# Reordering the Vector engine's work per step in the layer-B attention loop (projection results, softmax slot, head normalisation, weight splitting)

A Trainium2 kernel in raw Bass, reviewed for correctness before it was run.

## The reference

~~~python
import math
import jax, jax.numpy as jnp
from jax import lax
import numpy as np
D_MODEL = 1024
BATCH = 1
SEQ = 512
DEPTH = 2
PLE_DIM = 256
N_A = DEPTH // 2
N_B = DEPTH - N_A
SB_HEAD_DIM = 64
SB_HEADS = D_MODEL // SB_HEAD_DIM
SB_WIDTH = SB_HEADS * SB_HEAD_DIM
DIFF_QK_DIM = 64
DIFF_V_DIM = 2 * DIFF_QK_DIM
DIFF_HEADS = D_MODEL // DIFF_V_DIM
DIFF_QK_WIDTH = DIFF_HEADS * DIFF_QK_DIM
DIFF_WIDTH = DIFF_HEADS * DIFF_V_DIM
N_BUCKETS = 32
MAX_DISTANCE = 128
BLOCK_Q = 128
EPS = 1e-6
NEG_INF = -1e30
kernel_name = "yoco_stickbreak_diffattn_hybrid"
def rmsnorm(x, g):
    xf = x.astype(jnp.float32)
    y = xf * lax.rsqrt(jnp.mean(xf * xf, axis=-1, keepdims=True) + EPS)
    return (y * g.astype(jnp.float32)).astype(x.dtype)
def t5_bucket(dist):
    n = jnp.maximum(dist, 0)
    max_exact = N_BUCKETS // 2
    nf = jnp.maximum(n, 1).astype(jnp.float32)
    large = max_exact + (jnp.log(nf / max_exact) / math.log(MAX_DISTANCE / max_exact)
                         * (N_BUCKETS - max_exact)).astype(jnp.int32)
    large = jnp.minimum(large, N_BUCKETS - 1)
    return jnp.where(n < max_exact, n, large)
def to_blocks(a):
    b, s, h, d = a.shape
    return a.reshape(b, s // BLOCK_Q, BLOCK_Q, h, d).transpose(1, 0, 2, 3, 4)
def from_blocks(a):
    nb, b, tq, h, d = a.shape
    return a.transpose(1, 0, 2, 3, 4).reshape(b, nb * tq, h, d)
def stick_breaking_attention(q, k, v):
    s_len = k.shape[1]
    scale = 1.0 / math.sqrt(q.shape[-1])
    key_pos = jnp.arange(s_len)
    def block(args):
        qb, t0 = args
        z = jnp.einsum('bqhd,bkhd->bhqk', qb, k) * scale
        q_pos = t0 + jnp.arange(BLOCK_Q)
        past = key_pos[None, :] < q_pos[:, None]
        log_1m = jnp.where(past, jax.nn.log_sigmoid(-z), 0.0)
        rev = lax.cumsum(log_1m, axis=3, reverse=True)
        after = jnp.concatenate([rev[..., 1:], jnp.zeros_like(rev[..., :1])], axis=-1)
        w = jnp.where(past, jnp.exp(jax.nn.log_sigmoid(z) + after), 0.0)
        return jnp.einsum('bhqk,bkhd->bqhd', w, v)
    nb = s_len // BLOCK_Q
    t0s = jnp.arange(nb, dtype=jnp.int32) * BLOCK_Q
    return from_blocks(lax.map(block, (to_blocks(q), t0s)))
def differential_attention(q1, q2, k1, k2, v, lam, rel_bias):
    s_len = k1.shape[1]
    scale = 1.0 / math.sqrt(q1.shape[-1])
    key_pos = jnp.arange(s_len)
    table = rel_bias.astype(jnp.float32)
    def block(args):
        q1b, q2b, t0 = args
        q_pos = t0 + jnp.arange(BLOCK_Q)
        dist = q_pos[:, None] - key_pos[None, :]
        causal = dist >= 0
        bias = jnp.transpose(table[t5_bucket(dist)], (2, 0, 1))
        s1 = jnp.einsum('bqhd,bkhd->bhqk', q1b, k1) * scale + bias
        s2 = jnp.einsum('bqhd,bkhd->bhqk', q2b, k2) * scale + bias
        a1 = jax.nn.softmax(jnp.where(causal, s1, NEG_INF), axis=-1)
        a2 = jax.nn.softmax(jnp.where(causal, s2, NEG_INF), axis=-1)
        return jnp.einsum('bhqk,bkhe->bqhe', a1 - lam * a2, v)
    nb = s_len // BLOCK_Q
    t0s = jnp.arange(nb, dtype=jnp.int32) * BLOCK_Q
    return from_blocks(lax.map(block, (to_blocks(q1), to_blocks(q2), t0s)))
def setup_inputs(seed: int = 0) -> dict:
    key = jax.random.key(seed)
    ks = jax.random.split(key, 18)
    def nrm(k, shape, scale):
        return jax.random.normal(k, shape, jnp.float32) * scale
    def gain(k, shape):
        return 1.0 + 0.02 * jax.random.normal(k, shape, jnp.float32)
    fan = D_MODEL ** -0.5
    return {
        "x": nrm(ks[0], (BATCH, SEQ, D_MODEL), 1.0),
        "p": nrm(ks[1], (DEPTH, BATCH, SEQ, PLE_DIM), 1.0),
        "attn_norm": gain(ks[2], (DEPTH, D_MODEL)),
        "w_in_a": nrm(ks[3], (N_A, D_MODEL, 4 * SB_WIDTH), fan),
        "w_out_a": nrm(ks[4], (N_A, SB_WIDTH, D_MODEL), SB_WIDTH ** -0.5),
        "kv_norm": gain(ks[5], (D_MODEL,)),
        "w_kv": nrm(ks[6], (D_MODEL, 2 * DIFF_QK_WIDTH + DIFF_WIDTH), fan),
        "w_q_b": nrm(ks[7], (N_B, D_MODEL, 2 * DIFF_QK_WIDTH + DIFF_WIDTH), fan),
        "diff_lambda": nrm(ks[8], (N_B, 4, DIFF_QK_DIM), 0.1),
        "diff_subln": gain(ks[9], (N_B, DIFF_V_DIM)),
        "w_out_b": nrm(ks[10], (N_B, DIFF_WIDTH, D_MODEL), DIFF_WIDTH ** -0.5),
        "rel_bias": nrm(ks[11], (N_BUCKETS, DIFF_HEADS), 0.5),
        "ple_norm": gain(ks[12], (DEPTH, D_MODEL)),
        "w_ple_proj": nrm(ks[13], (DEPTH, PLE_DIM, D_MODEL), PLE_DIM ** -0.5),
        "w_ple_gate": nrm(ks[14], (DEPTH, D_MODEL, D_MODEL), fan),
        "final_norm": gain(ks[15], (D_MODEL,)),
    }
def reference(x, p, attn_norm, w_in_a, w_out_a, kv_norm, w_kv, w_q_b, diff_lambda, diff_subln,
              w_out_b, rel_bias, ple_norm, w_ple_proj, w_ple_gate, final_norm):
    b, s, _ = x.shape
    h = x
    shared_k1 = shared_k2 = shared_v = None
    for i in range(DEPTH):
        if i < N_A:
            hn = rmsnorm(h, attn_norm[i])
            proj = hn @ w_in_a[i]
            q, k, v, g = jnp.split(proj, 4, axis=-1)
            q, k, v = (t.reshape(b, s, SB_HEADS, SB_HEAD_DIM).astype(jnp.float32) for t in (q, k, v))
            o = stick_breaking_attention(q, k, v).reshape(b, s, SB_WIDTH).astype(h.dtype)
            h = h + (o * jax.nn.silu(g)) @ w_out_a[i]
        else:
            j = i - N_A
            if i == N_A:
                kv = rmsnorm(h, kv_norm) @ w_kv
                k1, k2, vv = jnp.split(kv, [DIFF_QK_WIDTH, 2 * DIFF_QK_WIDTH], axis=-1)
                shared_k1 = k1.reshape(b, s, DIFF_HEADS, DIFF_QK_DIM).astype(jnp.float32)
                shared_k2 = k2.reshape(b, s, DIFF_HEADS, DIFF_QK_DIM).astype(jnp.float32)
                shared_v = vv.reshape(b, s, DIFF_HEADS, DIFF_V_DIM).astype(jnp.float32)
            hn = rmsnorm(h, attn_norm[i])
            qg = hn @ w_q_b[j]
            q1, q2, g = jnp.split(qg, [DIFF_QK_WIDTH, 2 * DIFF_QK_WIDTH], axis=-1)
            q1 = q1.reshape(b, s, DIFF_HEADS, DIFF_QK_DIM).astype(jnp.float32)
            q2 = q2.reshape(b, s, DIFF_HEADS, DIFF_QK_DIM).astype(jnp.float32)
            lam_init = 0.8 - 0.6 * math.exp(-0.3 * i)
            lp = diff_lambda[j].astype(jnp.float32)
            lam = jnp.exp(jnp.sum(lp[0] * lp[1])) - jnp.exp(jnp.sum(lp[2] * lp[3])) + lam_init
            o = differential_attention(q1, q2, shared_k1, shared_k2, shared_v, lam, rel_bias)
            o = rmsnorm(o, diff_subln[j]) * (1.0 - lam_init)
            o = o.reshape(b, s, DIFF_WIDTH).astype(h.dtype)
            h = h + (o * jax.nn.silu(g)) @ w_out_b[j]
        gate = jax.nn.sigmoid(rmsnorm(h, ple_norm[i]) @ w_ple_gate[i])
        h = h + gate * (p[i] @ w_ple_proj[i])
    return rmsnorm(h, final_norm)
_drawn_inputs = setup_inputs
def setup_inputs(seed=0):
    import zlib
    import numpy as np
    out = dict(_drawn_inputs(seed))
    spreads = {}
    factors = {'attn_norm': 3.943,
     'kv_norm': 6.016,
     'diff_subln': 25.184,
     'ple_norm': 41.932,
     'final_norm': 8.164}
    for name, (base, spread) in spreads.items():
        noise = np.random.default_rng([zlib.crc32(name.encode()), seed]).standard_normal(out[name].shape)
        drawn = base * np.exp(spread * noise) if base else spread * noise
        out[name] = __import__('jax').numpy.asarray(drawn.astype(out[name].dtype))
    for name, factor in factors.items():
        out[name] = (out[name] * factor).astype(out[name].dtype)
    return out
~~~

## The kernel before

This version passed the check below.

Parts that the change does not touch are left out, as marked.

~~~python
from contextlib import ExitStack
import math
import numpy as np
import concourse.bass as bass
from concourse import mybir
F32 = mybir.dt.float32
F32R = mybir.dt.float32r
ALU = mybir.AluOpType
ACT = mybir.ActivationFunctionType
AX = mybir.AxisListType
D = 1024
S = 512
NT = D // 128
DP = 256
HEADS_A = 16
HEADS_B = 8
NB = 32
EPS = 1e-6
LAM_INIT = 0.8 - 0.6 * math.exp(-0.3 * 1)
NEG = -1e30
UNIT = 1024
U_G, U_V, U_Q, U_O, U_P, U_T, U_LAYER = 0, 8, 16, 32, 40, 44, 52
R_G, R_Q, R_O, R_P, R_T, R_LAYER = 0, 8, 24, 32, 40, 48
UNITS = 2 * U_LAYER
BW = 640
GROUPS = [[(3, 0), (2, 128)], [(1, 0)], [(0, 0)]]
GCOLS = [384, 384, 512]
NGA = 3 * HEADS_A
NSB = 4 * HEADS_B
COPIES = [(6, 1024, 256), (5, 512, 512), (4, 0, 512)]
def build(nc, xT, pT, w_units, gains, subln, lamp, table, onehot, scratch, outT):
    with ExitStack() as ctx:
        def sb(name, shape, dt=F32, where=ctx):
            return where.enter_context(nc.sbuf_tensor(name, shape, dt))
        def sem(name):
            return ctx.enter_context(nc.semaphore(name))
        bank = [ctx.enter_context(nc.psum_tensor(f"bank{i}", [128, 512], F32)) for i in range(8)]
# ... lines 38 to 45 left out
        rmc = sb("rms_col", [128, 4])
        ssq = sb("ssq", [128, S])
        sq = sb("sq", [128, S])
        tmp = sb("tmp", [128, 2, S])
# ... lines 50 to 158 left out
        s_nln = sem("s_nln")
        s_nrm = sem("s_nrm")
        s_on = sem("s_on")
        s_fin = sem("s_fin")
        s_out = sem("s_out")
# ... lines 164 to 199 left out
        def _(pe):
            def mm3(out, lh, ll, rh, rl, start, stop, last=None):
                pe.matmul(out, lhsT=lh, rhs=rh, start=start, stop=False, skip_group_check=True)
                pe.matmul(out, lhsT=lh, rhs=rl, start=False, stop=False, skip_group_check=True)
# ... lines 204 to 208 left out
            def open_unit(u, slot, r):
                pe.wait_ge(s_wl, u + 1)
                if not isinstance(r, int) or r >= 2:
                    pe.wait_ge(s_read, r - 1)
            def unit(u, slot, which, r, ready=None):
                open_unit(u, slot, r)
                for k in range(NT):
                    if ready is not None:
                        pe.wait_ge(ready[0], ready[1] + k + 1)
                    last = product(slot, which, k, k == 0, k == NT - 1)
                last.then_inc(s_unit, 1)
            def stat(v):
                pe.wait_ge(s_ss, 9 * (v + 1))
                pe.matmul(bank[6][:, :], lhsT=ones[:, :], rhs=ssq[:, :], start=True, stop=True)
                for i in range(4):
                    last = pe.matmul(bank[7][:, i:i + 1], lhsT=ssq[:, 128 * i:128 * i + 128],
                                     rhs=ones[:, 0:1], start=(i == 0), stop=True, skip_group_check=True)
                last.then_inc(s_stat, 1)
# ... lines 227 to 290 left out
            def block_a(P, Pm, dense, attend):
                a0 = P * 6 - 6 if isinstance(P, int) else P * 6 + (-6)
                u0 = P * 2 + U_Q
                for l in range(6):
                    am = (Pm * 6 + l - 6) % 12
# ... lines 296 to 313 left out
            def tiles(L, U, R, which, ready):
                with pe.Fori(0, 2) as it:
                    for j in range(4):
                        unit(it * 4 + (L * U_LAYER + U + j), j, which, it * 4 + (L * R_LAYER + R + j),
                             ready if j == 0 else None)
            def out_early(L, k):
                for c in range(2):
# ... lines 321 to 348 left out
            PT = [(4, 0, 0, 2), (5, 0, 512, 1), (6, 0, 1024, 0), (5, 384, 896, 1)]
# ... lines 350 to 364 left out
            def head_b(hd):
                if hd > 0:
                    pe.wait_ge(s_on, hd)
                for j in (2, 3, 1, 0):
                    w = S - 128 * j
# ... lines 370 to 380 left out
            def block_b(P):
                for l in range(8):
# ... lines 383 to 387 left out
                    if P < 4 and l < 6:
                        for m in range(16 * l // 3, 16 * (l + 1) // 3):
                            c, k = m // 8, m % 8
                            if k == 0:
                                open_unit(U_LAYER + U_Q + 4 * P + c, c, R_LAYER + R_Q + 4 * P + c)
                            last = product(c, 0, k, k == 0, k == NT - 1)
                            if k == NT - 1:
# ... lines 395 to 403 left out
            def gate_project(L):
                v = 2 * L
                for n in range(NT):
                    unit(L * U_LAYER + U_G + n, n % 4, 0, L * R_LAYER + R_G + n,
                         (s_xl, 8 * v) if n == 0 else None)
                    if n == 0:
                        stat(v)
# ... lines 411 to 463 left out
        def _(act):
            def split_hi(u, slot, gain):
                if gain:
                    act.wait_ge(s_wg, u + (1 - U_LAYER))
                elif isinstance(u, int):
                    act.wait_ge(s_wd[slot % 2], 16 * (u // 2) + 16)
                act.wait_ge(s_unit, u - 3) if not isinstance(u, int) or u > 3 else None
                act.activation(wh[:, slot, :], wf[:, slot % 2, :], ACT.Copy).then_inc(s_wh, 1)
            def split_hi_loop(it, c, step, slot):
# ... lines 473 to 521 left out
            def slot_a(a, am, P, Pm, l, dense, attend):
# ... lines 523 to 545 left out
                if dense and l in (0, 2):
                    c = U_Q + 2 + l // 2
                    slot = (2 * Pm + 2 + l // 2) % 4
                    if isinstance(P, int):
# ... lines 550 to 563 left out
                if attend and not last:
                    act.wait_ge(s_ex, a + 1)
                    act.activation(buf, buf, ACT.Ln, bias=1.0).then_inc(s_ln, 1)
            P_it = [None]
            def block_a(P, Pm, dense, attend):
                for l in range(6):
# ... lines 570 to 613 left out
            def slot_b(a):
# ... lines 615 to 641 left out
                if a >= 9 and a % 4 == 1:
                    hd = (a - 9) // 4
                    act.wait_ge(s_nst, hd + 1)
                    if hd > 0:
                        act.wait_ge(s_og, HEADS_A + 1 + hd)
                    act.activation(ssq[:, :], bank[6][:, :], ACT.Ln, scale=1.0 / 128, bias=EPS)\
                       .then_inc(s_nln, 1)
                    act.wait_ge(s_nln, hd + 1)
                    act.activation(ssq[:, :], ssq[:, :], ACT.Exp, scale=-0.5).then_inc(s_nrm, 1)
            def load_bias(hd):
                src = scratch[hd].rearrange("p n -> (p n)")[127:127 + 128 * (BW - 1)]
                act.dma_start(bt[:, hd % 2, :], src.rearrange("(p n) -> p n", n=BW - 1)[:, 0:S])\
                   .then_inc(s_bt[hd % 2], 16)
            def dense_b(P, l):
                if P < 4:
                    if l in (0, 2, 3, 5):
                        c = (0, 2, 3, 5).index(l)
                        u = U_LAYER + U_Q + 4 * P + c + 2
                        split_hi(u, u % 4, gained(u))
                    if l in (2, 3, 5, 6):
                        c = (2, 3, 5, 6).index(l)
                        act.wait_ge(s_read, R_LAYER + R_Q + 4 * P + c + 1)
                        if P >= 2:
# ... lines 665 to 690 left out
                    split_hi(U_O + 1 + l // 2, 1 + l // 2, False)
            for a in range(NGA, NGA + 2):
                slot_a(a, a % 12, 9, 1, 0, False, True)
            split_heads(0, 6, 15)
            split_heads(0, 7, 17)
            act.wait_ge(s_ol, NT)
            act.dma_start(pstage[0][:, :, :], pT[0].rearrange("k p t -> p k t")).then_inc(s_p, 16)
            act.dma_start(oh, onehot).then_inc(s_tb, 16)
            act.wait_ge(s_tb0, 1)
            act.dma_start(tb[0:NB, :], table).then_inc(s_tb, 16)
            act.wait_ge(s_tb, 32)
            out_project(0)
            embed(0)
            embed_gate(0)
            gate_project(1)
            act.preload_act_table_set("natural_log_exp_and_others")
            for i in range(2):
                act.wait_ge(s_bout[i], 16 * (HEADS_B // 2))
            load_bias(0)
            load_bias(1)
            values(1)
            for P in range(5):
                for l in range(8):
                    slot_b(8 * P + l - 8)
                    dense_b(P, l)
                    if P == 4 and l < 5:
                        split_heads(1, l, HEADS_A + l + 2)
                    if P == 4 and l in (5, 6):
                        split_hi(U_LAYER + U_O + l - 3, l - 3, False)
                    if P == 4 and l == 7:
                        split_heads(1, 5, HEADS_A + 7)
            for a in range(NSB, NSB + 6):
                slot_b(a)
                if a == NSB + 3:
                    split_heads(1, 6, HEADS_A + 8)
            split_heads(1, 7, HEADS_A + 9)
            act.wait_ge(s_ol, 2 * NT)
            act.dma_start(pstage[1][:, :, :], pT[1].rearrange("k p t -> p k t")).then_inc(s_p, 16)
            out_project(1)
            embed(1)
            embed_gate(1)
            norm(4)
        @block.vector
        def _(dve):
            def split_lo(u, slot):
                dve.wait_ge(s_wh, u + 1)
                dve.tensor_tensor(wl[:, slot, :], wf[:, slot % 2, :], wh[:, slot, :], ALU.subtract)\
                   .then_inc(s_wl, 1)
            def clear(v):
                if v > 0:
                    dve.wait_ge(s_stat, v)
                dve.memset(ssq[:, :], 0.0).then_inc(s_ss, 1)
            def stream_lo(v, k, gain):
                src, out, hi = tile(h, k), tile(pl[v % 2], k), tile(ph[v % 2], k)
                dve.wait_ge(s_xh, k + (8 * v + 1))
                if gain is None:
                    dve.tensor_tensor(out, src, hi, ALU.subtract).then_inc(s_xl, 1)
                else:
                    dve.scalar_tensor_tensor(out, src, gain, hi, ALU.mult, ALU.subtract).then_inc(s_xl, 1)
            def add_squares(v, k):
                dve.wait_ge(s_sq, k + (8 * v + 1))
                dve.wait_ge(s_ss, k + (9 * v + 1))
                dve.tensor_tensor(ssq[:, :], ssq[:, :], sq[:, :], ALU.add).then_inc(s_ss, 1)
            def scaled(u, r, slot, t):
                dve.wait_ge(s_unit, u + 1)
                dve.tensor_tensor(tmp[:, t, :], bank[slot % 2][:, :], rms[:, :], ALU.mult).then_inc(s_read, 1)
            def gate_project(L):
                for n in range(NT):
                    u, r = L * U_LAYER + U_G + n, L * R_LAYER + R_G + n
                    split_lo(u + 2, (u + 2) % 4)
                    if n == 0:
                        dve.wait_ge(s_rms, 4 * L + 2)
                    if n >= 2:
                        dve.wait_ge(s_silu, NT * L + n - 1)
                    scaled(u, r, n, n % 2)
            def values(L):
                dve.wait_ge(s_silu, NT * (L + 1))
                with dve.Fori(0, 2) as half:
                    for j in range(4):
                        c = L * U_LAYER + U_V + j + 2
                        split_lo(half * 4 + c, (j + 2) % 4)
                    for i in range(4):
                        dst = bass.ds(half * 512 + 1024 * i, 512)
                        dve.wait_ge(s_vh, half * 4 + (8 * L + i + 1))
                        dve.scalar_tensor_tensor(pl[1][:, dst], bank[2 + i][:, :], rmc[:, i:i + 1],
                                                 ph[1][:, dst], ALU.mult, ALU.subtract).then_inc(s_vl, 1)
            def slot_a(a, am, P, Pm, l, dense, attend):
                qh, ql, kh, kl = aqk
                if dense and l in (2, 4):
                    which = l // 2 - 1
                    scaled(P * 2 + (U_Q + which), None, which, which)
                if dense and l in (3, 5):
                    which = (l - 3) // 2
                    dst, hi = (ql, kl)[which], (qh, kh)[which]
                    dve.wait_ge(s_qh, P * 2 + (which + 1))
                    dve.scalar_tensor_tensor(dst[:, Pm, :], tmp[:, which, :], (0.125, 1.0)[which],
                                             hi[:, Pm, :], ALU.mult, ALU.subtract).then_inc(s_qk, 1)
                if attend and not (isinstance(a, int) and (a < 1 or a > NGA)):
                    b = (am - 1) % 12
                    w = GCOLS[b % 3]
                    dve.wait_ge(s_lh, a)
                    dve.tensor_tensor(all_[:, b % 4, 0:w], asp[:, b % 2, 0:w], alh[:, b % 4, 0:w],
                                      ALU.subtract).then_inc(s_ll, 1)
                if attend and not (isinstance(a, int) and (a < 2 or a > NGA + 1)):
                    b = (am - 2) % 12
                    w = GCOLS[b % 3]
                    dve.wait_ge(s_we, a - 1)
                    if not (isinstance(a, int) and a < 4):
                        dve.wait_ge(s_av, a - 3)
                    dve.tensor_copy(awh[:, b % 2, 0:w], aw[:, b % 2, 0:w]).then_inc(s_ph, 1)
                    dve.wait_ge(s_ph, a - 1)
                    dve.tensor_tensor(awl[:, b % 2, 0:w], aw[:, b % 2, 0:w], awh[:, b % 2, 0:w],
                                      ALU.subtract).then_inc(s_pl, 1)
                if attend and not (isinstance(a, int) and (a < 6 or a > NGA + 3)) and (am - 6) % 3 == 0:
                    hd = ((am - 6) // 3) % 2
                    head_out(a, hd, P, l)
                if dense and l in (0, 2):
                    split_lo(P * 2 + (U_Q + 2 + l // 2), (2 * Pm + 2 + l // 2) % 4)
                if attend and not (isinstance(a, int) and a >= NGA):
                    w = GCOLS[am % 3]
                    buf = asp[:, am % 2, 0:w]
                    dve.wait_ge(s_ln, a + 1)
                    dve.scalar_tensor_tensor(buf, bank[2 + am % 4][:, 0:w], 0.0, buf, ALU.max, ALU.add)\
                       .then_inc(s_sp, 1)
            def head_out(a, hd, P, l):
                p = P - 2
                rows = slice(64 * hd, 64 * hd + 64)
                t = gp[rows, p * S:(p + 1) * S] if isinstance(p, int) else gp[rows, bass.ds(p * S, S)]
                dve.wait_ge(s_av, a - 3)
                dve.tensor_tensor(t, bank[6 + hd][rows, :], t, ALU.mult).then_inc(s_og, 1)
            def block_a(P, Pm, dense, attend):
                for l in range(6):
                    slot_a(P * 6 + (l - 6), (Pm * 6 + l - 6) % 12, P, Pm, l, dense, attend)
            def split_heads(L, p):
                dve.wait_ge(s_oh, NT * L + p + 1)
                dve.tensor_tensor(X(pl[0], p), tile(gp, p), X(ph[0], p), ALU.subtract).then_inc(s_ol, 1)
            def out_project(L):
                v = 2 * L + 1
                def body(it):
                    for j in range(4):
                        c = L * U_LAYER + U_O + j
                        k = it * 4 + j
                        if k >= 2:
                            split_lo(it * 4 + (c + 2), (j + 2) % 4)
                        dve.wait_ge(s_unit, it * 4 + (c + 1))
                        dve.tensor_tensor(tile(h, k), tile(h, k), bank[j % 2][:, :], ALU.add).then_inc(s_read, 1)
                        stream_lo(v, k, gcol(3 + L, k))
                        add_squares(v, k)
                        if L == 0:
                            b = 2 + 2 * (k % 2)
                            dve.wait_ge(s_brow, k + 1)
                            if k >= 2:
                                dve.wait_ge(s_bout[k % 2], 16 * (k // 2))
                            dve.tensor_copy(brow[k % 2][:, 0:512], bank[b][:, :]).then_inc(s_bst, 1)
                            dve.tensor_copy(brow[k % 2][:, 512:BW], bank[b + 1][:, 0:BW - 512]).then_inc(s_bst, 1)
                for it in range(2):
                    body(it)
            def embed_gate(L):
                dve.wait_ge(s_pfh, L + 1)
                dve.tensor_tensor(psplit[L][1][:, :, :], pstage[L][:, :, :], psplit[L][0][:, :, :],
                                  ALU.subtract).then_inc(s_pfl, 1)
                if L == 0:
                    for i in range(2):
                        dve.wait_ge(s_bout[i], 16 * (HEADS_B // 2))
                for n in range(4):
                    u = L * U_LAYER + U_P + n
                    split_lo(u + 2, (u + 2) % 4)
                    for nn in range(2):
                        dve.wait_ge(s_ple if nn == 0 else s_unit, 4 * L + n + 1 if nn == 0 else u + 1)
                        dve.tensor_copy(tile(gp, 2 * n + nn), bank[nn][:, :]).then_inc(s_read, 1)
                v = 2 * L + 2
                clear(v)
                dve.wait_ge(s_rms, 2 * (2 * L + 2))
                for n in range(NT):
                    u = L * U_LAYER + U_T + n
                    if u + 2 < UNITS:
                        split_lo(u + 2, (u + 2) % 4)
                    scaled(u, None, n, n % 2)
                    t = tmp[:, n % 2, :]
                    dve.wait_ge(s_sig, NT * L + n + 1)
                    dve.tensor_tensor(t, t, tile(gp, n), ALU.mult).then_inc(s_gm, 1)
                    dve.wait_ge(s_gm, NT * L + n + 1)
                    dve.tensor_tensor(tile(h, n), tile(h, n), t, ALU.add).then_inc(s_hg, 1)
                    if L == 0:
                        stream_lo(v, n, None)
                    add_squares(v, n)
            def combine(a):
                w, c = S - 128 * (a % 4), 8 * (a % 2)
                dve.wait_ge(s_e, 2 * a + 2)
                dve.reciprocal(small[:, c + 6:c + 8], small[:, c + 4:c + 6]).then_inc(s_rc, 1)
                dve.wait_ge(s_rc, a + 1)
                dve.tensor_scalar(small[:, c + 7:c + 8], small[:, c + 7:c + 8], lam[:, 3:4], None, ALU.mult)\
                   .then_inc(s_nr, 1)
                dve.tensor_scalar(e1[:, a % 4, 0:w], e1[:, a % 4, 0:w], small[:, c + 6:c + 7], None, ALU.mult)\
                   .then_inc(s_e1n, 1)
                dve.wait_ge(s_nr, a + 1)
                dve.wait_ge(s_e1n, a + 1)
                dve.scalar_tensor_tensor(e1[:, a % 4, 0:w], e2[:, a % 2, 0:w], small[:, c + 7:c + 8],
                                         e1[:, a % 4, 0:w], ALU.mult, ALU.add).then_inc(s_pr, 1)
            def slot_b(a):
                if 0 <= a < NSB:
                    hd = a // 4
                    w, c = S - 128 * (a % 4), 8 * (a % 2)
                    if a % 4 == 0:
                        dve.wait_ge(s_bt[hd % 2], 16 * (hd // 2) + 16)
                    if a >= 4:
                        dve.wait_ge(s_tr, a - 3)
                    if a >= 2:
                        dve.wait_ge(s_pr, a - 1)
                    for side, buf in enumerate((e1[:, a % 4, 0:w], e2[:, a % 2, 0:w])):
                        dve.wait_ge(s_s, 2 * a + side + 1)
                        dve.tensor_tensor_reduce(buf, bank[2 + side][:, 0:w], bt[:, hd % 2, S - w:S], 1.0, -3e38,
                                                 ALU.add, ALU.max, small[:, c + side:c + side + 1])\
                           .then_inc(s_ttr, 1)
                    dve.wait_ge(s_ttr, 2 * a + 2)
                    dve.tensor_scalar(small[:, c + 2:c + 4], small[:, c:c + 2], -1.0, None, ALU.mult)\
                       .then_inc(s_nm, 1)
                if 1 <= a < NSB + 1:
                    combine(a - 1)
                for n in range(3):
                    hd, r = divmod(a - 4 - n, 4)
                    if r == 0 and 0 <= hd < HEADS_B:
                        b, c, w = COPIES[n]
                        dve.wait_ge(s_pth, 3 * hd + n + 1)
                        dve.tensor_tensor(ptl[:, c:c + w], bank[b][:, 0:w], pth[:, c:c + w], ALU.subtract)\
                           .then_inc(s_pte, 1)
                if a >= 10 and a % 4 == 2:
                    hd = (a - 10) // 4
                    dve.wait_ge(s_nrm, hd + 1)
                    dve.tensor_tensor(ssq[:, :], bank[7][:, :], ssq[:, :], ALU.mult).then_inc(s_on, 1)
            def dense_b(P, l):
                if P < 4:
                    if l in (0, 2, 3, 5):
                        u = U_LAYER + U_Q + 4 * P + (0, 2, 3, 5).index(l) + 2
                        split_lo(u, u % 4)
                    if l in (3, 4, 6, 7):
                        c = (3, 4, 6, 7).index(l)
                        dve.wait_ge(s_qh, 2 * (HEADS_A // 2) + 4 * P + c + 1)
                        dve.scalar_tensor_tensor(bqk[c][1][:, P % 2, :], tmp[:, c % 2, :], (1.0, 0.125)[c // 2],
                                                 bqk[c][0][:, P % 2, :], ALU.mult, ALU.subtract)\
                           .then_inc(s_qk, 1)
                    if l in (2, 3, 5, 6):
                        c = (2, 3, 5, 6).index(l)
                        scaled(U_LAYER + U_Q + 4 * P + c, None, c, c % 2)
            dve.memset(tb[NB:NB + 1, :], NEG).then_inc(s_tb0, 1)
            dve.wait_ge(s_trf, 2)
            dve.tensor_scalar(neg1[:, :], ones[:, :], -1.0, None, ALU.mult).then_inc(s_one, 1)
            dve.tensor_copy(tri[:, :], trif[:, :]).then_inc(s_one, 1)
            dve.tensor_scalar(future[:, :], trif[:, :], -NEG, None, ALU.mult).then_inc(s_one, 1)
            dve.memset(small[:, 0:8], 0.0).then_inc(s_vl, 1)
            dve.memset(small[:, 8:16], 0.0).then_inc(s_og, 1)
            clear(0)
            dve.wait_ge(s_lp, 32)
            dve.tensor_tensor(lpp, lp[:, 0:4:2, :], lp[:, 1:4:2, :], ALU.mult).then_inc(s_lam, 1)
            dve.wait_ge(s_lam, 1)
            dve.tensor_reduce(lam[:, 0:2], lpp, AX.X, ALU.add).then_inc(s_lam, 1)
            dve.tensor_scalar(sub[:, :], sub[:, :], 1.0 - LAM_INIT, None, ALU.mult).then_inc(s_lam, 1)
            dve.wait_ge(s_cst, 16)
            split_lo(0, 0)
            dve.wait_ge(s_idn, 2)
            dve.tensor_copy(idr[:, :], trif[:, :]).then_inc(s_one, 1)
            for k in range(NT):
                stream_lo(0, k, gcol(0, k))
                add_squares(0, k)
            split_lo(1, 1)
            gate_project(0)
            values(0)
            block_a(0, 0, True, False)
            block_a(1, 1, True, True)
            with dve.Fori(1, 4) as it:
                block_a(it * 2, 0, True, True)
                block_a(it * 2 + 1, 1, True, True)
            for l in range(6):
                slot_a(42 + l, (42 + l) % 12, 8, 0, l, False, True)
                split_heads(0, l)
                if l in (2, 4):
                    split_lo(U_O + 1 + l // 2, 1 + l // 2)
            for a in range(NGA, NGA + 4):
                slot_a(a, a % 12, 9, 1, a - NGA, False, True)
            split_heads(0, 6)
            split_heads(0, 7)
            clear(1)
            out_project(0)
            embed_gate(0)
            gate_project(1)
            dve.wait_ge(s_lame, 1)
            dve.tensor_tensor(lam[:, 2:3], lam[:, 1:2], lam[:, 0:1], ALU.subtract).then_inc(s_lam, 1)
            dve.wait_ge(s_lam, 4)
            dve.tensor_scalar(lam[:, 3:4], lam[:, 2:3], -LAM_INIT, None, ALU.add).then_inc(s_lam, 1)
            values(1)
            dve.wait_ge(s_lam, 5)
            for P in range(5):
                for l in range(8):
                    slot_b(8 * P + l - 8)
                    dense_b(P, l)
                    if P == 4 and l < 5:
                        split_heads(1, l)
                    if P == 4 and l in (5, 6):
                        split_lo(U_LAYER + U_O + l - 3, l - 3)
                    if P == 4 and l == 7:
                        split_heads(1, 5)
            for a in range(NSB, NSB + 7):
                slot_b(a)
                if a == NSB + 3:
                    split_heads(1, 6)
            split_heads(1, 7)
            clear(3)
            out_project(1)
            embed_gate(1)
            dve.wait_ge(s_rms, 10)
            for k in range(NT):
                dve.scalar_tensor_tensor(tile(h, k), tile(h, k), gcol(5, k), rms[:, :], ALU.mult, ALU.mult)\
                   .then_inc(s_fin, 1)
        @block.gpsimd
        def _(pool):
            pool.memset(ones[:, :], 1.0).then_inc(s_trf, 1)
            pool.memset(trif[:, :], -1.0).then_inc(s_t0, 1)
            pool.wait_ge(s_t0, 1)
            pool.affine_select(out=trif[:, :], in_=trif[:, :], compare_op=ALU.is_ge, fill=0.0, base=0,
                               pattern=[[-1, 128]], channel_multiplier=1).then_inc(s_trf, 1)
            pool.wait_ge(s_one, 3)
            pool.memset(trif[:, :], 0.0).then_inc(s_idn, 1)
            pool.wait_ge(s_idn, 1)
            pool.affine_select(out=trif[:, :], in_=trif[:, :], compare_op=ALU.not_equal, fill=1.0, base=0,
                               pattern=[[-1, 128]], channel_multiplier=1).then_inc(s_idn, 1)
            def value_columns(n, slot):
                for src, dst in ((ph[1], vph), (pl[1], vpl)):
                    view = src[:, :].rearrange("p (i c) -> p i c", i=4)
                    pool.tensor_copy(dst[:, slot, :, :], view[:, :, bass.ds(n * 128, 128)]).then_inc(s_vp, 1)
            def pair_columns(P, Pm):
                if not (isinstance(P, int) and P < 2):
                    pool.wait_ge(s_av, P * 6 - 6)
                value_columns(P, Pm)
            pool.wait_ge(s_vl, 9)
            pair_columns(0, 0)
            pair_columns(1, 1)
            with pool.Fori(1, 4) as it:
                pair_columns(it * 2, 0)
                pair_columns(it * 2 + 1, 1)
            def gain(u, g, per):
                k0 = 0 if per == 128 else 2 * (u % 4)
                t = wf[:, u % 2, :].rearrange("p (k c) -> p k c", c=per)
                n = UNIT // per
                pool.wait_ge(s_wd[u % 2], 16 * (u // 2) + 16)
                col = gn[:, g * NT + k0:g * NT + k0 + n].rearrange("p (k o) -> p k o", o=1).to_broadcast([128, n, per])
                pool.tensor_tensor(t, t, col, ALU.mult).then_inc(s_wg, 1)
            def gate_head(a):
                hd = (a - 10) // 4
                pool.wait_ge(s_on, hd + 1)
                pool.tensor_tensor(tile(gp, hd), ssq[:, :], tile(gp, hd), ALU.mult).then_inc(s_og, 1)
            for n in range(U_V):
                gain(U_LAYER + U_G + n, 2, 128)
            for n in range(U_Q - U_V):
                gain(U_LAYER + U_V + n, 1, 512)
                if n < 4:
                    for m in range(2 * n, 2 * n + 2):
                        pool.wait_ge(s_silu, NT + m + 1)
                        if m == 0:
                            pool.wait_ge(s_lam, 3)
                        pool.tensor_scalar(tile(gp, m), tile(gp, m), sub[:, 0:1], None, ALU.mult).then_inc(s_silc, 1)
            q_units = [(U_LAYER + U_Q + n, 1 if n % 4 < 2 else 2) for n in range(16)]
            for n in range(2):
                gain(*q_units.pop(0), 128)
            pool.wait_ge(s_vl, 17)
            for P in range(5):
                for l in range(8):
                    a = 8 * P + l - 8
                    if P < 4 and l in (0, 2, 3, 5) and q_units:
                        gain(*q_units.pop(0), 128)
                    if a >= 10 and a % 4 == 2:
                        gate_head(a)
            for a in range(NSB, NSB + 7):
                if a % 4 == 2:
                    gate_head(a)
def bucket_rows():
    dist = 511 - np.arange(BW)
    n = np.maximum(dist, 0)
    nf = np.maximum(n, 1).astype(np.float32)
    half = NB // 2
    large = half + (np.log(nf / half) / np.float32(math.log(128 / half)) * (NB - half)).astype(np.int32)
    b = np.where(n < half, n, np.minimum(large, NB - 1))
    rows = np.zeros((NB + 1, BW), np.float32)
    for j in range(BW):
        rows[b[j] if dist[j] >= 0 else NB, j] = 1.0
    return rows
def kernel(x, p, attn_norm, w_in_a, w_out_a, kv_norm, w_kv, w_q_b, diff_lambda, diff_subln, w_out_b,
           rel_bias, ple_norm, w_ple_proj, w_ple_gate, final_norm):
    import concourse.bacc as _bacc
    from concourse.bass_utils import run_bass_kernel_spmd as _run
    def cols(w):
        k, n = w.shape
        return w.reshape(k // 128, 128, n // 128, 128).transpose(2, 1, 0, 3).reshape(n // 128, 128, -1)
    def slabs(w):
        return w.reshape(4, 2, 128, w.shape[1] // 512, 512).transpose(3, 0, 2, 1, 4).reshape(-1, 128, UNIT)
    def pairs(w):
        u = cols(w).reshape(4, 2, 128, 256).transpose(0, 2, 1, 3).reshape(4, 128, 512)
        return np.concatenate([u, np.zeros_like(u)], axis=2)
    def woven(*parts):
        return np.stack(parts, axis=1).reshape(-1, 128, UNIT)
    w_in, w_oa, w_qb, w_ob = w_in_a[0], w_out_a[0], w_q_b[0], w_out_b[0]
    units = np.concatenate([
        cols(w_in[:, 3 * D:]), slabs(w_in[:, 2 * D:3 * D]),
        woven(cols(w_in[:, :D]), cols(w_in[:, D:2 * D])),
        cols(w_oa), pairs(w_ple_proj[0]), cols(w_ple_gate[0]),
        cols(w_qb[:, D:]), slabs(w_kv[:, D:]),
        woven(cols(w_kv[:, :512]), cols(w_kv[:, 512:D]), cols(w_qb[:, :512]), cols(w_qb[:, 512:D])),
        cols(w_ob), pairs(w_ple_proj[1]), cols(w_ple_gate[1])])
    gains = np.stack([attn_norm[0], kv_norm, attn_norm[1], ple_norm[0], ple_norm[1], final_norm])
    arrays = {
        "xT": x[0].T.reshape(NT, 128, S),
        "pT": p[:, 0].transpose(0, 2, 1).reshape(2, DP // 128, 128, S),
        "w_units": units,
        "gains": gains.reshape(6, NT, 128).transpose(2, 0, 1).reshape(128, 6 * NT),
        "subln": diff_subln.reshape(128, 1),
        "lamp": np.broadcast_to(diff_lambda.reshape(1, 256), (128, 256)),
        "table": rel_bias,
        "onehot": bucket_rows(),
    }
    arrays = {f"in_{n}": np.ascontiguousarray(v) for n, v in arrays.items()}
    nc = _bacc.Bacc("TRN2", target_bir_lowering=False, num_devices=1)
    ins = [nc.dram_tensor(n, v.shape, F32, kind="ExternalInput").ap() for n, v in arrays.items()]
    scratch = nc.dram_tensor("bias_rows", (HEADS_B, 128, BW), F32, kind="Internal").ap()
    outT = nc.dram_tensor("outT", (NT, 128, S), F32, kind="ExternalOutput").ap()
    build(nc, *ins, scratch, outT)
    got = _run(nc, [arrays], core_ids=[0]).results[0]["outT"]
    return np.ascontiguousarray(got.reshape(D, S).T).reshape(1, S, D)
~~~

## The change

Each step of the layer-B loop on VectorE should first drain the finished q/k projections out of PSUM and produce their low halves, so that TensorE gets its banks back and ScalarE gets its input sooner. `dense_b` is therefore split into `results_b`, run before `slot_b`, and `weights_b`, run after it. Inside `results_b` the PSUM evacuation now precedes the low-half subtraction. The multiply that normalises a finished head moves to the front of `slot_b`, so bank 7 is released earlier.

~~~diff
--- before.py
+++ after.py
@@ -887,8 +887,12 @@
                 dve.wait_ge(s_e1n, a + 1)
                 dve.scalar_tensor_tensor(e1[:, a % 4, 0:w], e2[:, a % 2, 0:w], small[:, c + 7:c + 8],
                                          e1[:, a % 4, 0:w], ALU.mult, ALU.add).then_inc(s_pr, 1)
             def slot_b(a):
+                if a >= 10 and a % 4 == 2:
+                    hd = (a - 10) // 4
+                    dve.wait_ge(s_nrm, hd + 1)
+                    dve.tensor_tensor(ssq[:, :], bank[7][:, :], ssq[:, :], ALU.mult).then_inc(s_on, 1)
                 if 0 <= a < NSB:
                     hd = a // 4
                     w, c = S - 128 * (a % 4), 8 * (a % 2)
                     if a % 4 == 0:
@@ -913,26 +917,23 @@
                         b, c, w = COPIES[n]
                         dve.wait_ge(s_pth, 3 * hd + n + 1)
                         dve.tensor_tensor(ptl[:, c:c + w], bank[b][:, 0:w], pth[:, c:c + w], ALU.subtract)\
                            .then_inc(s_pte, 1)
-                if a >= 10 and a % 4 == 2:
-                    hd = (a - 10) // 4
-                    dve.wait_ge(s_nrm, hd + 1)
-                    dve.tensor_tensor(ssq[:, :], bank[7][:, :], ssq[:, :], ALU.mult).then_inc(s_on, 1)
-            def dense_b(P, l):
+            def results_b(P, l):
                 if P < 4:
-                    if l in (0, 2, 3, 5):
-                        u = U_LAYER + U_Q + 4 * P + (0, 2, 3, 5).index(l) + 2
-                        split_lo(u, u % 4)
+                    if l in (2, 3, 5, 6):
+                        c = (2, 3, 5, 6).index(l)
+                        scaled(U_LAYER + U_Q + 4 * P + c, None, c, c % 2)
                     if l in (3, 4, 6, 7):
                         c = (3, 4, 6, 7).index(l)
                         dve.wait_ge(s_qh, 2 * (HEADS_A // 2) + 4 * P + c + 1)
                         dve.scalar_tensor_tensor(bqk[c][1][:, P % 2, :], tmp[:, c % 2, :], (1.0, 0.125)[c // 2],
                                                  bqk[c][0][:, P % 2, :], ALU.mult, ALU.subtract)\
                            .then_inc(s_qk, 1)
-                    if l in (2, 3, 5, 6):
-                        c = (2, 3, 5, 6).index(l)
-                        scaled(U_LAYER + U_Q + 4 * P + c, None, c, c % 2)
+            def weights_b(P, l):
+                if P < 4 and l in (0, 2, 3, 5):
+                    u = U_LAYER + U_Q + 4 * P + (0, 2, 3, 5).index(l) + 2
+                    split_lo(u, u % 4)
             dve.memset(tb[NB:NB + 1, :], NEG).then_inc(s_tb0, 1)
             dve.wait_ge(s_trf, 2)
             dve.tensor_scalar(neg1[:, :], ones[:, :], -1.0, None, ALU.mult).then_inc(s_one, 1)
             dve.tensor_copy(tri[:, :], trif[:, :]).then_inc(s_one, 1)
@@ -980,10 +981,11 @@
             values(1)
             dve.wait_ge(s_lam, 5)
             for P in range(5):
                 for l in range(8):
+                    results_b(P, l)
                     slot_b(8 * P + l - 8)
-                    dense_b(P, l)
+                    weights_b(P, l)
                     if P == 4 and l < 5:
                         split_heads(1, l)
                     if P == 4 and l in (5, 6):
                         split_lo(U_LAYER + U_O + l - 3, l - 3)
~~~

## The check

The check is the build for the chip, then a run in the instruction-level simulator with its race detector on. The run must end, and the outputs must be finite and agree with the reference within bounds. The ways it can end:

A. it passes
B. a data race: two accesses to the same memory (SBUF, PSUM or DRAM) that nothing orders, a PSUM bank conflict among them
C. a semaphore race: a wait that different increments can meet, or an increment or clear that is not ordered with a wait and can change what the wait sees
D. deadlock or hang: instructions wait on each other for ever, whether the build finds the cycle, the simulator stops, or the run times out
E. NaN or inf turns up in an output or on the way
F. wrong values: finite, but they differ from the reference by more than the check allows
G. a read of memory that was never written or still holds another tile's data, or an access out of bounds
H. the build refuses the kernel: no space, an operand or instruction that the hardware rules do not allow, or a check of the builder such as low-precision accumulation
I. the chip stops the program with an error

## The review, before the run

**Counts.** `scaled` still runs c = 0..3 at l = 2, 3, 5, 6. The low halves still run at l = 3, 4, 6, 7, and `split_lo` at l = 0, 2, 3, 5. The totals and order of `s_read`, `s_qk`, `s_wl` and `s_on` are unchanged. No instruction, shape or dtype changes, so numerics, bounds and build rules are as before.

**Deadlock, projections.** TensorE's chunks are m = 0–4, 5–9, 10–15, 16–20, 21–25, 26–31 for l = 0..5. Units therefore end at l = 1, 2, 4, 5, one step before VectorE's `scaled`. Units c = 2 and 3 open at l = 3 and 4. Their weights are split at l = 0 and 2, and their banks are read at l = 2 and 3. The low half of c waits on `s_qh`, which ScalarE issues in its previous step. No cycle appears, assuming TensorE's hidden slot uses the same index a.

**Deadlock, head multiply.** It waits `s_nrm` from ScalarE slot 4hd+9, which needs the statistics matmul in bank 6. Tile 4hd+8's transposes also write bank 6, so the statistics must come earlier on TensorE. They then need nothing from VectorE slot 4hd+10. The Pool chain `s_on` → `s_og` → next Ln still closes one head later.

**PSUM banks.** Banks 0 and 1 are guarded by `s_unit` and `s_read`. Bank 7 is guarded by `pe.wait_ge(s_on, hd)`. `ssq` passes ScalarE → VectorE → Pool through `s_nrm`, `s_on` and `s_og`. These are safe.

**`tmp`, across engines.** ScalarE's read of `tmp[c%2]` is covered because the low half waits on `s_qh` before that half is rewritten.

**`tmp`, within VectorE.** This is the doubtful place. The low half of c reads `tmp[:, c % 2, :]`, and `scaled` of c+2 overwrites it. No wait names that read.

Before the change the cover was indirect. At l = 3 the order was low half c0, then `scaled` c1. The latter's `s_read` led to ScalarE's high half c1, then to `s_qh`, which low half c1 waited for at l = 4. So low half c0 was known complete before `scaled` c2 at l = 5. The same chain served c1 → c3.

Now `scaled` c1 precedes low half c0, so its `s_read` says nothing about that read. For P = 0 every a is negative and `slot_b` is empty. The VectorE stream is:

- l = 3: `scaled` c1, low c0 (reads tmp0), `split_lo` Q+4
- l = 4: low c1 (reads tmp1)
- l = 5: `scaled` c2 (writes tmp0), `split_lo` Q+5
- l = 6: `scaled` c3 (writes tmp1), low c2

The waits between low c0 and `scaled` c2 are:

- `s_wh` for Q+4, which needs unit Q+0 and a gain;
- `s_qh` for c1, which follows `s_read` of c1, issued before low c0;
- `s_unit` for Q+2, which needs the l = 0 split and `s_read` of c0.

None descends from low c0 or from anything after it. `s_qk` is not waited on here by VectorE. The pair c1 → c3 is bare in the same way. From P = 1 on, `dve.wait_ge(s_ttr, 2 * a + 2)` in `slot_b` restores an order.

Only VectorE's issue order remains. On silicon a write after an earlier read is probably harmless; the Trainium skill's VectorE page warns of stale same-engine reads after writes, not of this direction. The check, however, is a race detector.

The kernel itself hints at what the detector wants. `if a >= 2: dve.wait_ge(s_pr, a - 1)` is VectorE waiting on VectorE. It protects `e2[:, a % 2, 0:w]`, read by `combine(a-2)`, from the next write. That is a pure write-after-read on one engine. Every other VectorE reuse found in the visible code has a semaphore path. Values should stay right, so a failure would be a reported race on `tmp`. The remaining doubt is whether the detector accepts issue order for a write after a read.

Least trusted: `results_b`, with `scaled` placed before the low half, in P = 0.

A 0.34, B 0.55, C 0.02, D 0.06, E 0.005, F 0.01, G 0.005, H 0.005, I 0.005

Forecast: B

## The result

The version failed with a data race.

~~~text
RaceCondition: Single-core race (core 0)
WRITE(tmp) without proper synchronization with prior op READ(tmp) which is DVE instruction #475, but this WRITE is only synchronized with DVE instructions through #474.
Prior Instruction I-5718 : DVE TensorScalarPtr wait:S[s_qh]>=17 out=[dt.float32r@b_k1l_set:[[1024, 128], [1, 512]]] in=[dt.float32@tmp_set:[[1024, 128], [1, 512]], 1, dt.float32r@b_k1h_set:[[1024, 128], [1, 512]]] op0=AluOpType.mult reverse0=False op1=AluOpType.subtract reverse1=False apply_transpose=False is_tensor_scalar_addr=False is_scalar_tensor_tensor=True is_tensor_tensor_scan=False negate_second_output=False  update:S[s_qk]++1
Current Instruction I-5724 : DVE TensorTensor wait:S[s_unit]>=71 out=[dt.float32@tmp_set:[[1024, 128], [1, 512]]] in=[dt.float32@bank0_set:[[512, 128], [1, 512]], dt.float32@rms_set:[[512, 128], [1, 512]]] op=AluOpType.mult  update:S[s_read]++1
~~~

## The repair

A later version passed the same check. Against the failing version:

~~~diff
--- before.py
+++ after.py
@@ -916,18 +916,20 @@
                     if r == 0 and 0 <= hd < HEADS_B:
                         b, c, w = COPIES[n]
                         dve.wait_ge(s_pth, 3 * hd + n + 1)
                         dve.tensor_tensor(ptl[:, c:c + w], bank[b][:, 0:w], pth[:, c:c + w], ALU.subtract)\
                            .then_inc(s_pte, 1)
             def results_b(P, l):
                 if P < 4:
                     if l in (2, 3, 5, 6):
                         c = (2, 3, 5, 6).index(l)
+                        if 4 * P + c >= 2:
+                            dve.wait_ge(s_qk, 2 * (HEADS_A // 2) + 4 * P + c - 1)
                         scaled(U_LAYER + U_Q + 4 * P + c, None, c, c % 2)
                     if l in (3, 4, 6, 7):
                         c = (3, 4, 6, 7).index(l)
                         dve.wait_ge(s_qh, 2 * (HEADS_A // 2) + 4 * P + c + 1)
                         dve.scalar_tensor_tensor(bqk[c][1][:, P % 2, :], tmp[:, c % 2, :], (1.0, 0.125)[c // 2],
                                                  bqk[c][0][:, P % 2, :], ALU.mult, ALU.subtract)\
                            .then_inc(s_qk, 1)
             def weights_b(P, l):
                 if P < 4 and l in (0, 2, 3, 5):
~~~

## Why

**The pair.** The prior instruction waits `S[s_qh]>=17`. The low half waits `2 * (HEADS_A // 2) + 4 * P + c + 1` = 16 + 4P + c + 1, so 17 means P = 0, c = 0. It runs at l = 3 and reads `tmp[:, 0, :]`.

The current instruction waits `S[s_unit]>=71`. `scaled` waits u + 1 with u = 52 + 16 + 4P + c, so 71 means P = 0, c = 2. It runs at l = 5 and overwrites `tmp[:, 0, :]` from bank0.

**Why it is unordered.** `results_b` puts `scaled` before the low half. With P = 0 every slot index is negative, so `slot_b` adds nothing. The VectorE order is:

- l = 3: `scaled` c1, low c0, `split_lo`
- l = 4: low c1
- l = 5: `scaled` c2

In l = 3 `scaled` c1 stands directly before low c0. That fits the tool's numbers: low c0 is #475, and the write is synchronised only through #474. The latest VectorE event proved complete is the `s_read` of `scaled` c1. ScalarE waits for it (`act.wait_ge(s_read, R_LAYER + R_Q + 4 * P + c + 1)`), and VectorE gets it back through the `s_qh` wait of low c1. Low c0 comes one instruction later and falls outside that proof.

Before the change, `dense_b` ran low c0 first and `scaled` c1 second. The same `s_read` → `s_qh` chain then proved low c0 complete before c2 was evacuated. That order was a side effect: no wait named the read of `tmp`.

**The repair.** It adds, before `scaled`, `dve.wait_ge(s_qk, 2 * (HEADS_A // 2) + 4 * P + c - 1)`. Each of the eight layer-A blocks raises `s_qk` twice, giving 16. Low half number g = 4P + c then brings it to 17 + g. The last reader of this half of `tmp` is number g − 2, which brings it to 15 + g, exactly the value awaited. For c2 at P = 0 that is 17.

This is a real completion edge from reader to next writer, so it cures the fault and does not merely silence the check. It cannot deadlock: low c0, c1, c2 and c3 run at l = 3, 4, 6 and 7. The matching `scaled` of c2 and c3 run at l = 5 and 6 of the same trip. Those of c0 and c1 run at l = 2 and 3 of the next trip. Each awaited increment is therefore earlier in VectorE's own order.

The guard `if 4 * P + c >= 2:` skips the two projections that have no layer-B predecessor.

**Not involved.** The repair leaves in place the earlier head multiply, the later `weights_b` and the placing of `results_b` before `slot_b`. The repaired version passes with all three, so none of them needed undoing.

**Not settled.** The run stopped at the first race. By the code, low c1 → `scaled` c3 at P = 0 was equally bare; this was not run. From P = 1 the wait `dve.wait_ge(s_ttr, 2 * a + 2)` in `slot_b` should supply an order without the new wait; this was not run. Putting the low half back before `scaled` would restore the old chain and might also pass; this was not run.

## On a chip

Harm on a chip is unlikely, though nothing was run on one: `split_lo` and low c1 lie between the read and the overwrite, and the Trainium skill's page "PSUM — Partial Sum Buffer" calls the VectorE queue strict FIFO. The stale-data hazard that the skill's VectorE page reports as measured between unsynchronised VectorE instructions is a read after a write; it reports none for a write after a read. That the checker alone objects is therefore an inference from those pages and the code.

## The review in hindsight

The review was right in letter, buffer, trip and pair of instructions. The deciding step was to ask what each wait proves once the two statements had changed places: "`scaled` c1 precedes low half c0, so its `s_read` says nothing about that read." It then listed every wait between low c0 and `scaled` c2 and showed that none descends from the read. The tool's "only synchronized with DVE instructions through #474" states the same gap.

It also saw that an empty `slot_b` leaves P = 0 bare, and held that `s_ttr` covers the later trips, which the code supports but no run tested.

The 0.34 left on a pass rested on one open question, whether the detector accepts issue order for a write after a read on one engine. The review had good evidence against that in `if a >= 2: dve.wait_ge(s_pr, a - 1)`, and the run confirmed that reading. No real flaw stands out.

## What to carry to other kernels

When two statements on one engine change places, list the buffers each one reads and rewrites, and find which semaphore event proved the old read complete before the next write. An event posted before the read proves nothing about it, even if the engine waits on that event's consequences afterwards. In this run the race detector did not accept VectorE's issue order for a write after a read. Check the first trips of a software pipeline separately, because the stages that supply waits later may still be empty there.
